# A change to a kernel

A Trainium2 kernel in Tile. Each change is traced through the code before it is run; then its result is given, and at the end why.

## The inputs

From the reference program:

~~~python
D_MODEL = 1024
BATCH = 1
SEQ = 512
DEPTH = 1
DEC_BATCH = 8
DEC_SEQ = 4
PAST_LEN = 2048
PAGE_SIZE = 128
RET_HEADS = 4
RET_DK = 128
RET_DV = 256
RET_CHUNK = 128
MLA_HEADS = 8
MLA_Q_LORA = 384
MLA_KV_LORA = 256
MLA_D_NOPE = 128
MLA_D_ROPE = 64
MLA_D_V = 128
MLA_Q_BLOCK = 128
N_MEM = 256
X_HEADS = 4
X_HD = 64
N_BRANCH = 3
D_FF = -(-8 * D_MODEL // (3 * 256)) * 256
ROPE_BASE = 10000.0
RMS_EPS = 1e-6
IN_SIZES = (RET_HEADS * RET_DK, RET_HEADS * RET_DK, RET_HEADS * RET_DV, RET_HEADS * RET_DV,
            MLA_Q_LORA, MLA_KV_LORA, MLA_D_ROPE, X_HEADS * X_HD, N_BRANCH * D_MODEL)
D_IN = (2 * RET_HEADS * RET_DK + 2 * RET_HEADS * RET_DV + MLA_Q_LORA + MLA_KV_LORA
        + MLA_D_ROPE + X_HEADS * X_HD + N_BRANCH * D_MODEL)
kernel_name = 'hybrid_retention_mla_memory_decoder_step'
~~~

The reference program's inputs, by name, type and shape:

~~~text
x_prompt: float32 [1, 512, 1024]
x_sample: float32 [8, 4, 1024]
mem_prompt: float32 [1, 256, 1024]
cache_ckv: float32 [1, 160, 128, 256]
cache_kpe: float32 [1, 160, 128, 64]
page_table: int32 [8, 16]
state_ret: float32 [1, 8, 4, 128, 256]
cache_mem_k: float32 [1, 8, 256, 4, 64]
cache_mem_v: float32 [1, 8, 256, 4, 64]
norm_mix_pre: float32 [1, 1024]
norm_mix_post: float32 [1, 1024]
norm_ffn_pre: float32 [1, 1024]
norm_ffn_post: float32 [1, 1024]
norm_mem: float32 [1, 1024]
norm_q_lat: float32 [1, 384]
norm_kv_lat: float32 [1, 256]
w_in: float32 [1, 1024, 7104]
w_uq: float32 [1, 384, 1536]
w_uk: float32 [1, 8, 256, 128]
w_uv: float32 [1, 8, 256, 128]
w_mem_k: float32 [1, 1024, 256]
w_mem_v: float32 [1, 1024, 256]
w_ret_o: float32 [1, 1024, 1024]
w_mla_o: float32 [1, 1024, 1024]
w_x_o: float32 [1, 256, 1024]
w_out: float32 [1, 1024, 1024]
w_ffn_gate: float32 [1, 1024, 2816]
w_ffn_up: float32 [1, 1024, 2816]
w_ffn_down: float32 [1, 2816, 1024]
~~~

## The kernel

This version passes the check below. Parts that the changes do not touch are left out, as marked.

~~~python
import numpy as np
from contextlib import ExitStack, nullcontext
import concourse.bass as bass
import concourse.tile as tile
from concourse import mybir
from concourse._compat import with_exitstack
F32 = mybir.dt.float32
F32R = mybir.dt.float32r
BF16 = mybir.dt.bfloat16
I32 = mybir.dt.int32
U32 = mybir.dt.uint32
AF = mybir.ActivationFunctionType
ALU = mybir.AluOpType
AX = mybir.AxisListType
PSUM = bass.MemoryType.PSUM
D = 1024
NP, NS, NT = 512, 32, 544
HALF = 272
HALVES = ((0, HALF), (HALF, NT))
RH, DK, DV = 4, 128, 256
MH, QL, KVL, DR = 8, 384, 256, 64
DB, DS, PAST, PG = 8, 4, 2048, 128
XH, XD, NM = 4, 64, 256
DFF = 2816
NF = DFF // 128
EPS = 1e-6
MSCALE = float((128 + 64) ** -0.5)
XSCALE = float(XD ** -0.5)
NEG = -1e30
G_PRE, G_POST, G_FPRE, G_FPOST, G_MEM, G_Q, G_KV = 0, 8, 16, 24, 32, 40, 43
T_RQ, T_RK, T_RV, T_RG, T_CQ, T_CKV, T_KPE, T_XQ, T_G = 0, 4, 8, 16, 24, 27, 29, 30, 32
def _lg():
    return np.log1p(-np.exp2(np.float32(-5.0) - np.arange(RH, dtype=np.float32))).astype(np.float32)
GAM128 = [float(np.exp(np.float32(128.0) * g)) for g in _lg()]
GAM4 = [float(np.exp(np.float32(4.0) * g)) for g in _lg()]
def host_constants():
    f = np.float32
    pos = np.concatenate([np.arange(NP), np.tile(PAST + np.arange(DS), DB)]).astype(f)
    def rope_tab(half):
        inv = np.power(10000.0, (-np.arange(half, dtype=f) / f(half)).astype(np.float64)).astype(f)
        ang = (pos[None, :] * inv[:, None]).astype(np.float64)
        c, s = np.cos(ang).astype(f), np.sin(ang).astype(f)
        rep = 128 // (2 * half)
        return np.tile(np.concatenate([c, c]), (rep, 1)), np.tile(np.concatenate([s, -s]), (rep, 1))
    cr, sr = rope_tab(64)
# ... lines 46 to 51 left out
    qdec = np.tile(np.stack([np.exp((i + 1) * g) for g in lg])[None], (128, 1, 1)).astype(f)
# ... lines 53 to 56 left out
    kdecs[:] = np.tile(np.stack([np.exp((3 - t) * g) * ks for g in lg], 1), (4, 1))
    same = (bt[:, None] // 4) == (bt[None, :] // 4)
    dt_ = t[None, :] - t[:, None]
    decs = np.zeros((128, RH, 32), f)
    decs[:] = np.tile(np.stack([np.where(same & (dt_ >= 0), np.exp(np.maximum(dt_, 0) * g), 0) * ks for g in lg], 1), (4, 1, 1))
    bmask = np.zeros((128, DB), f)
    bmask[:96] = np.tile((bt[:, None] // 4) == np.arange(8)[None, :], (3, 1))
# ... lines 64 to 72 left out
C_CM, C_DEC, C_QDEC, C_DECS, C_KDEC, C_KDECS, C_BM, C_SM, C_END = np.cumsum(
    [0, 128, 512, 512, 128, 4, 4, 8, 16]).tolist()
def blocks(w):
    k, n = w.shape
    return np.ascontiguousarray(w.reshape(k // 128, 128, n // 128, 128).transpose(2, 1, 0, 3)).reshape(n // 128, 128, k)
def host_layout(x_prompt, x_sample, mem_prompt, cache_ckv, cache_kpe, page_table, state_ret,
# ... lines 79 to 104 left out
    n["w_ukT"] = c(uk.reshape(2, 4, 256, 128).transpose(0, 3, 1, 2)).reshape(2, 128, 1024)
    pair = lambda a: a.reshape(4, 2, 2, 128, 128).transpose(0, 3, 2, 1, 4).reshape(4, 128, 512)
    n["w_ukv"] = c(np.concatenate([pair(uk), pair(w_uv[0])], 2))
    n["w_mk"] = blocks(w_mem_k[0])
    n["w_mv"] = c(w_mem_v[0].reshape(2, 4, 128, 256).transpose(0, 2, 1, 3)).reshape(2, 128, 1024)
# ... lines 110 to 112 left out
    n["w_out"] = blocks(w_out[0])
    n["w_fg"] = blocks(w_ffn_gate[0])
    n["w_fu"] = blocks(w_ffn_up[0])
    n["w_fd"] = blocks(w_ffn_down[0])
    n["tabs"], n["small"], n["ident"], n["pidx"] = host_constants()
    return n
OUTS = {"yT": (D, NT), "ckvT": (KVL, NT), "kpeT": (DR, NT), "ret_p": (RH, DK, DV),
# ... lines 120 to 126 left out
    kp, kv = cs(r["kpeT"])
    return (yp.reshape(1, NP, D), ys.reshape(DB, DS, D),
            cp.reshape(1, 1, NP, KVL), kp.reshape(1, 1, NP, DR),
            cv.reshape(1, DB, DS, KVL), kv.reshape(1, DB, DS, DR),
            r["ret_p"].reshape(1, 1, RH, DK, DV),
            c(r["ret_s"].reshape(RH, DK, DB, DV).transpose(2, 0, 1, 3)).reshape(1, DB, RH, DK, DV),
            c(r["mkT"].T).reshape(1, 1, NM, XH, XD), r["mv"].reshape(1, 1, NM, XH, XD))
@with_exitstack
def step(ctx: ExitStack, tc: tile.TileContext, I, O):
    nc = tc.nc
    V, S, G, PE, SY = nc.vector, nc.scalar, nc.gpsimd, nc.tensor, nc.sync
    live = []
    halfs = (slice(0, 64), slice(64, 128))
    AB = [4]
    SQB = [3]
    NA, FB = 4, 31
    WQ = [SY]
    RB = [5, 5, 4]
    def pool(name, side="left", bufs=1, **kw):
        live.append(tc.alloc_tile_pool(name=name, bufs=bufs, side=side, reuse_waits="tile", **kw))
        return live[-1]
    def free(*ps):
        for p in ps:
            live.remove(p)
            p.release()
    cst = pool("cst")
    ring = pool("ring")
    mm = pool("mm", space=PSUM)
    mmx = pool("mmx", space=PSUM)
    MX = [1, 0]
    def mm_tile(name):
        MX[1] += 1
        if MX[1] % (2 + MX[0]) < MX[0]:
            return mmx.tile([128, 512], F32, tag="mmx", name=name, bufs=MX[0])
        return mm.tile([128, 512], F32, tag="mm", name=name, bufs=2)
    def f32(ap):
        return ap.bitcast(F32)
    def wraw(src, n):
        raw = ring.tile([128, 512], F32, tag="wr", name="wr", bufs=RB[0])[:, :n]
        WQ[0].dma_start(raw, src)
        return raw
    def wload(src, n, lo=V):
        raw = wraw(src, n)
        wh = ring.tile([128, 512], F32R, tag="wh", name="wh", bufs=RB[1])[:, :n]
        wl = ring.tile([128, 512], F32R, tag="wl", name="wl", bufs=RB[2])[:, :n]
        S.copy(wh, raw)
        lo.tensor_tensor(wl, raw, f32(wh), op=ALU.subtract)
        return wh, wl
    def wk(src, lo=V):
        n = src.shape[1]
        return [(*wload(src[:, c:min(c + 512, n)], min(512, n - c), lo), 0, min(512, n - c) // 128) for c in range(0, n, 512)]
    done = []
    def dense(ws, xh, xl, evac, halves=HALVES, ps=None):
        if ps is None:
            ps = [mm_tile("mm") for _ in halves]
        nk = sum(k for _, _, _, k in ws)
        for p, (s, e) in zip(ps, halves):
            i = 0
            for wh, wl, off, kc in ws:
                for k in range(kc):
                    a = wh[:, off + 128 * k:off + 128 * k + 128]
                    b = wl[:, off + 128 * k:off + 128 * k + 128]
                    PE.matmul(p[:, :e - s], lhsT=a, rhs=xh[i][:, s:e], start=i == 0, stop=False)
                    PE.matmul(p[:, :e - s], lhsT=a, rhs=xl[i][:, s:e], start=False, stop=False)
                    done.append(PE.matmul(p[:, :e - s], lhsT=b, rhs=xh[i][:, s:e], start=False, stop=i == nk - 1))
                    i += 1
        for p, (s, e) in zip(ps, halves):
            evac(p[:, :e - s], s, e)
    def split(x, hi, lo):
        S.copy(hi, x)
        V.tensor_tensor(lo, x, f32(hi), op=ALU.subtract)
    def rsqrt(ss, n, width, out, mult=1.0):
        p = ss.shape[0]
        v = cst.tile([128, 8], F32, tag="rs_v", name="rs_v", bufs=4)[:p, :n]
        y = cst.tile([128, 8], F32, tag="rs_y", name="rs_y", bufs=4)[:p, :n]
        t = cst.tile([128, 8], F32, tag="rs_t", name="rs_t", bufs=4)[:p, :n]
        k = cst.tile([128, 8], I32, tag="rs_k", name="rs_k", bufs=4)[:p, :n]
        V.tensor_scalar(v, ss, mult / width, mult * EPS, op0=ALU.mult, op1=ALU.add)
        V.tensor_scalar(k, v.bitcast(I32), 1, None, op0=ALU.logical_shift_right)
        V.tensor_scalar(y.bitcast(I32), k, -1.0, float(0x5F3759DF), op0=ALU.mult, op1=ALU.add)
        for it in range(3):
            V.tensor_tensor(t, y, y, op=ALU.mult)
            V.scalar_tensor_tensor(t, t, -0.5, v, op0=ALU.mult, op1=ALU.mult)
            V.scalar_tensor_tensor(out if it == 2 else y, t, 1.5, y, op0=ALU.add, op1=ALU.mult)
    def together(first, loads):
        for d in loads:
            tc.add_manual_dep(first.ins, d.ins.name,
                              mybir.DependencyInfo(mybir.DependencyClass.Sync, mybir.DependencyReason.DATA), reason="together")
    ident = cst.tile([128, 128], F32, tag="ident", name="ident")
    gains = cst.tile([128, 45], F32, tag="gains", name="gains")
    ones = cst.tile([128, 1], F32, tag="ones", name="ones")
    SY.dma_start(gains, I["gains"])
    V.memset(ones, 1.0)
    def gain(c):
        return gains[:, c:c + 1]
    def col_stats(at, sq, halves, width, out=None, r=None, r0=None, tag="at", bufs=None):
        bl = []
        for i, (s, e) in enumerate(halves):
            o = s
            while o < e:
                c = min(128, e - o)
                st = min(o, halves[-1][1] - 128)
                bl.append((st, o - st, o - s, c, i))
                o += c
        ps = at.tile([128, 512], F32, tag=tag, name="st", bufs=bufs or AB[0])
        for j, b in enumerate(bl):
            for i, q in enumerate(sq):
                PE.matmul(ps[:, j:j + 1], lhsT=q[:, b[0]:b[0] + 128], rhs=ones, start=i == 0, stop=i == len(sq) - 1)
        nb = len(bl)
        if r is None:
            r = cst.tile([128, 8], F32, tag="rs_r", name="rs_r", bufs=4)
        if r0 is None:
            rsqrt(ps[:, :nb], nb, width, r[:, :nb])
        else:
            f = cst.tile([128, 8], F32, tag="rs_f", name="rs_f", bufs=2)
            V.tensor_tensor(f[:, :nb], ps[:, :nb], r0[:, :nb], op=ALU.mult)
            V.tensor_tensor(f[:, :nb], f[:, :nb], r0[:, :nb], op=ALU.mult)
            rsqrt(f[:, :nb], nb, width, r[:, :nb])
            V.tensor_tensor(r[:, :nb], r[:, :nb], r0[:, :nb], op=ALU.mult)
        pbs = []
        for i, (s, e) in enumerate(halves):
            pb = at.tile([128, 512], F32, tag=tag, name="sb", bufs=bufs or AB[0])
            for j, (_, r0, o, c, h) in enumerate(bl):
                if h == i:
                    PE.matmul(pb[:, o:o + c], lhsT=r[:, j:j + 1].to_broadcast([128, 128]),
                              rhs=ident[:, r0:r0 + c], start=True, stop=True)
            pbs.append(pb[:, :e - s])
            if out is not None:
                (S.copy if i else V.tensor_copy)(out[:, s:e], pb[:, :e - s])
        return r, pbs
    big = pool("big")
    latp = pool("latp")
    small = latp.tile([128, C_END], F32, tag="small", name="small")
    def slot(name, dt=F32):
        return big.tile([128, NT], dt, tag="big", name=name, bufs=41)
    xp = pool("xp", "right")
    at = pool("at0", "right", space=PSUM)
    AB[0] = 2
    def at_tile(name):
        return at.tile([128, 512], F32, tag="at", name=name, bufs=AB[0])
    def sq_tile(name):
        return at.tile([128, 512], F32, tag="sq", name=name, bufs=SQB[0])
    first = {}
    cqw = []
    uh, ul = [], []
    xs = slot("xs")
    for k in range(8):
        x = xp.tile([128, NT], F32, tag="x", name="x", bufs=8)
        SY.dma_start(x, I["xT"][128 * k:128 * k + 128, :])
        h = slot("uh", F32R)
        l = slot("ul", F32R)
        V.tensor_scalar(h, x, gain(G_PRE + k), None, op0=ALU.mult)
        V.scalar_tensor_tensor(l, x, gain(G_PRE + k), f32(h), op0=ALU.mult, op1=ALU.subtract)
        if k == 0:
            S.square(xs, x)
        else:
            sq = xp.tile([128, NT], F32, tag="sq", name="sq", bufs=7)
            S.square(sq, x)
            G.tensor_tensor(xs, xs, sq, op=ALU.add)
        uh.append(h)
        ul.append(l)
        if k < 2:
            cqw.append(wload(I["w_in"][T_CQ][:, 512 * k:512 * k + 512], 512))
            first[T_CQ] = [(*w, 0, 4) for w in cqw]
        if k == 3:
            first[T_CQ + 1] = wk(I["w_in"][T_CQ + 1], G)
    SY.dma_start(ident, I["ident"])
    first[T_CQ + 2] = wk(I["w_in"][T_CQ + 2], G)
    tabs = latp.tile([128, 2, NT], F32, tag="tabs", name="tabs")
    cosP, sinP = tabs[:, 0, :], tabs[:, 1, :]
    rtab = [slot("rtab") for _ in range(2)]
    R1 = slot("R1")
    r1 = cst.tile([128, 8], F32, tag="r1", name="r1")
    def slot512(name, dt=F32):
        return slot(name, dt)[:, :512]
    free(xp)
    keep = pool("keep", "right")
    mk = keep.tile([128, 2, NM], F32, tag="mk", name="mk")
    mv = keep.tile([128, 2, NM], F32, tag="mv", name="mv")
    qla = keep.tile([128, 2, DB, MH, DS], F32, tag="qla", name="qla")
    qpz = [keep.tile([128, DB, MH // 2, 2, DS], F32, tag="qpz", name="qpz", bufs=2) for _ in range(2)]
    retp = pool("retp", "right")
    def w_in(t, evac, ps=None):
        dense(first.pop(t) if t in first else wk(I["w_in"][t]), uh, ul, evac, ps=ps)
    def tmp_tile(name, tag):
        return retp.tile([128, HALF], F32, tag=tag, name=name, bufs=2)
    def rope_evac(cos, sin, quarter, dst):
        def evac(p, s, e):
            n = e - s
            a = tmp_tile("rp_a", "rp_a")
            b = tmp_tile("rp_b", "rp_b")
            for o in range(0, 128, 2 * quarter):
                lo, hi = slice(o, o + quarter), slice(o + quarter, o + 2 * quarter)
                V.tensor_tensor(b[lo, :n], p[hi, :], sin[hi, s:e], op=ALU.mult)
                V.tensor_tensor(b[hi, :n], p[lo, :], sin[lo, s:e], op=ALU.mult)
            V.tensor_tensor(a[:, :n], p, cos[:, s:e], op=ALU.mult)
            G.tensor_tensor(dst[:, s:e], a[:, :n], b[:, :n], op=ALU.add)
        return evac
    def scale_evac(dst):
        def evac(p, s, e):
            V.tensor_tensor(dst[:, s:e], p, R1[:, s:e], op=ALU.mult)
        return evac
    cqh = [latp.tile([128, NP], F32R, tag="cqh", name="cqh", bufs=3) for _ in range(3)]
    cql = [latp.tile([128, NP], F32R, tag="cql", name="cql", bufs=3) for _ in range(3)]
    cqS = latp.tile([128, 3, NS], F32, tag="cqS", name="cqS")
    ckh = [latp.tile([128, NP], F32R, tag="ckh", name="ckh", bufs=2) for _ in range(2)]
    ckl = [latp.tile([128, NP], F32R, tag="ckl", name="ckl", bufs=2) for _ in range(2)]
    ckS = latp.tile([128, 2, NS], F32, tag="ckS", name="ckS")
    kpS = latp.tile([128, NS], F32, tag="kpS", name="kpS")
    kph = latp.tile([128, NP], F32R, tag="kph", name="kph")
    kpz = [latp.tile([128, NP], F32R, tag="kpz", name="kpz", bufs=2) for _ in range(2)]
    def latent_project(t0, n):
        raw, ss = [], slot("lss")
        for i in range(n):
            r_ = slot("lraw")
            sq = ss if i == 0 else slot("lsq")
            def evac(p, s, e):
                S.copy(r_[:, s:e], p)
                S.square(sq[:, s:e], p)
            w_in(t0 + i, evac, [sq_tile("mm"), sq_tile("mm")] if t0 + i == T_CQ + 1 else None)
# ... lines 347 to 350 left out
    def latent_stats(ss, width):
        rb = slot("lrb")
        col_stats(at, [ss], HALVES, width, rb, None, r1)
        return rb
    def latent_norm(raw, rb, g0, done):
        for i, x in enumerate(raw):
            V.scalar_tensor_tensor(x, x, gain(g0 + i), rb, op0=ALU.mult, op1=ALU.mult)
            done(i, x)
    def cq_done(i, x):
        split(x[:, :NP], cqh[i], cql[i])
        G.tensor_copy(cqS[:, i, :], x[:, NP:])
    def ckv_done(i, x):
        SY.dma_start(O["ckvT"][128 * i:128 * i + 128, :], x)
        split(x[:, :NP], ckh[i], ckl[i])
        G.tensor_copy(ckS[:, i, :], x[:, NP:])
# ... lines 366 to 375 left out
        G.tensor_tensor(rtab[j], rtab[j], R1, op=ALU.mult)
# ... lines 377 to 392 left out
    def sample_q(c2, j):
        w = [slot("wuq")[:, :384] for _ in range(2)]
        for i in range(2):
            SY.dma_start(w[i], I["w_uq"][2 * c2 + i][:, 384 * j:384 * j + 384])
        pq = sq_tile("pq")
        for k in range(3):
            for i in range(2):
                r = 32 * (2 * c2 + i)
                PE.matmul(pq[r:r + 32, :128], lhsT=cqS[:, k, :], rhs=w[i][:, 128 * k:128 * k + 128],
                          start=k == 0, stop=k == 2, tile_position=(0, r))
        rows = slice(64 * c2, 64 * c2 + 64)
        S.copy(qts[rows, 128 * j:128 * j + 128], pq[rows, :128])
    def sample_t():
        pq = sq_tile("pqT")
        for j in range(3):
            PE.transpose(pq[:, 128 * j:128 * j + 128], qts[:, 128 * j:128 * j + 128], ident)
        S.copy(qn.rearrange("p (c j) t -> p j c t", j=2), pq[:, :256].rearrange("p (j c t) -> p j c t", j=2, c=4))
        S.copy(qp.rearrange("p c t -> p (c t)"), pq[:, 256:384])
    def sample_pe():
        ra = retp.tile([128, 4, NS], F32, tag="ra", name="ra")
        rb = retp.tile([128, 4, NS], F32, tag="rb", name="rb")
# ... lines 414 to 418 left out
        G.tensor_tensor(qp, ra, rb, op=ALU.add)
# ... lines 420 to 442 left out
    at = pool("at1", "right", space=PSUM)
    AB[0], SQB[0] = 4, 1
    oh, ol = [], []
    sgS = retp.tile([128, RH, 2, NS], F32, tag="sgS", name="sgS")
    orS = retp.tile([128, DV], F32, tag="orS", name="orS")
    qm = retp.tile([128, RH, 288], F32, tag="qm", name="qm")
    G.memset(qm, 0.0)
    sm = retp.tile([128, NS], F32, tag="sm", name="sm")
    vtS = retp.tile([128, DV], F32, tag="vtS", name="vtS")
    kst, vst = [], []
    NEW = slice(96, 128)
# ... lines 454 to 473 left out
    def memory_kv(mrb, mr):
        for n in range(2):
            def evac(p, s, e):
                V.tensor_tensor(mk[:, n], p, mrb, op=ALU.mult)
            dense(wk(I["w_mk"][n]), mnh, mnl, evac, ((0, NM),))
# ... lines 479 to 493 left out
    def silu_evac(dst):
        def evac(p, s, e):
            z = tmp_tile("z", "rp_a")
            t = tmp_tile("zt", "rp_b")
            n = e - s
            V.tensor_tensor(z[:, :n], p, R1[:, s:e], op=ALU.mult)
            S.activation(t[:, :n], z[:, :n], AF.Tanh, scale=0.5)
            V.scalar_tensor_tensor(dst[:, s:e], t[:, :n], 1.0, z[:, :n], op0=ALU.add, op1=ALU.mult)
        return evac
    def gate_evac(dst):
        def evac(p, s, e):
            z = tmp_tile("gz", "rp_a")[:, :e - s]
            V.tensor_tensor(z, p, R1[:, s:e], op=ALU.mult)
            S.activation(dst[:, s:e], z, AF.Tanh, scale=0.5)
        return evac
    gA = []
    SH = (1, 2)
    def step_(h):
        if h in SH and steps:
            steps.pop(0)()
# ... lines 514 to 537 left out
        for b2 in range(DB // 2):
# ... lines 539 to 565 left out
    for h in range(RH):
        oh += [slot("oh", F32R) for _ in range(2)]
        ol += [slot("ol", F32R) for _ in range(2)]
        qT = retp.tile([128, NT], F32, tag="qT", name="qT", bufs=2)
        kT = retp.tile([128, NT], F32, tag="kT", name="kT", bufs=2)
# ... lines 571 to 573 left out
        vT = [retp.tile([128, NT], F32, tag="vT", name="vT", bufs=2) for _ in range(2)]
# ... lines 575 to 596 left out
        kd = retp.tile([128, 4, 128], F32, tag="kd", name="kd")
        S.mul(kd, pk, small[:, C_KDEC + h:C_KDEC + h + 1])
        vt = retp.tile([128, 4, DV], F32, tag="vt", name="vt")
# ... lines 600 to 606 left out
        kst.append(retp.tile([96, 128], F32R, tag="kst", name="kst", bufs=4))
        vst.append(retp.tile([96, DV], F32R, tag="vst", name="vst", bufs=4))
# ... lines 609 to 612 left out
        for c2 in range(2):
            pu = at_tile("pu").rearrange("p (c e) -> p c e", c=2)
            for c in range(2):
                cc = 2 * c2 + c
                PE.matmul(pu[:, c, :], lhsT=kd[:, cc, :], rhs=vt[:, cc, :], start=True, stop=True)
                s_ = retp.tile([128, DV], F32, tag="state", name="state", bufs=4)
# ... lines 619 to 624 left out
        ssq = retp.tile([128, 4], F32, tag="ssq", name="ssq", bufs=2)
        rr = retp.tile([128, 4], F32, tag="rr", name="rr", bufs=2)
        on = retp.tile([128, 4, DV], F32, tag="on", name="on", bufs=1)
# ... lines 628 to 640 left out
        sg = [retp.tile([128, NT], F32, tag="sg", name="sg", bufs=2) for _ in range(2)]
# ... lines 642 to 659 left out
    ssqS = retp.tile([128, 1], F32, tag="ssqS", name="ssqS")
    rrS = retp.tile([128, 1], F32, tag="rrS", name="rrS")
    onS = retp.tile([128, DV], F32, tag="onS", name="onS")
    S.activation(onS, orS, AF.Square, accum_out=ssqS)
    rsqrt(ssqS, 1, DV, rrS, 4.0)
    V.tensor_scalar(onS, orS, rrS, None, op0=ALU.mult)
# ... lines 666 to 668 left out
    ogS = retp.tile([128, 2, RH, NS], F32, tag="ogS", name="ogS")
# ... lines 670 to 674 left out
    at = pool("at1", "right", space=PSUM)
    sa = pool("sa", "right", space=PSUM)
    AB[0] = 2
    def sa_tile(name):
        return sa.tile([128, 512], F32, tag="sa", name=name, bufs=3)
    gp = pool("gp", "right")
    def gate_evac(dst):
        def evac(p, s, e):
            z = gp.tile([128, HALF], F32, tag="gz", name="gz", bufs=2)[:, :e - s]
            V.tensor_tensor(z, p, R1[:, s:e], op=ALU.mult)
            S.activation(dst[:, s:e], z, AF.Tanh, scale=0.5)
        return evac
    acc, gB = [], []
    gts_a = list(gA)
    def gate_a():
        t = gp.tile([128, NT], F32, tag="gt", name="gt", bufs=2)
        w_in(T_G + len(gts_a), gate_evac(t))
        gts_a.append(t)
    def branch_a(n):
        t = gts_a[n]
        a = slot("acc")
        def evac(p, s, e):
            V.scalar_tensor_tensor(a[:, s:e], t[:, s:e], 1.0, p, op0=ALU.add, op1=ALU.mult)
        dense(wk(I["w_ret_o"][n]), oh, ol, evac)
        acc.append(a)
# ... lines 700 to 705 left out
    pidx = smp.tile([128, 2], I32, tag="pidx", name="pidx")
    SY.dma_start(pidx, I["pidx"])
    ptk = smp.tile([128, DB * 16], I32, tag="ptk", name="ptk")
    SY.dma_start(ptk, I["ptab"].rearrange("b g -> (b g)").unsqueeze(0).to_broadcast([128, DB * 16]))
    ixk = smp.tile([128, DB * 16], U32, tag="ixk", name="ixk")
    ixv = smp.tile([128, DB * 8], U32, tag="ixv", name="ixv")
    V.tensor_scalar(ixk, ptk, 128.0, None, op0=ALU.mult)
# ... lines 713 to 719 left out
    olT = smp.tile([128, 2, MH, DB, DS], F32, tag="olT", name="olT")
    omS = latp.tile([128, MH, NS], F32, tag="omS", name="omS")
    paged = []
    def gate_b(n):
        t = slot("gB")
        w_in(T_G + 8 + n, gate_evac(t))
        gB.append(t)
# ... lines 727 to 730 left out
        units.append(lambda n=n: branch_a(n))
    gts = [None] * 8
    def gate_c(n):
        t = gts[n] = slot("gc") if n in (0, 1, 7) else xtp.tile([128, NT], F32, tag="gc", name="gc", bufs=5)
        w_in(T_G + 16 + n, gate_evac(t))
# ... lines 736 to 740 left out
    def deal(lead, size):
        need = ahead + int(share * blocks_[0])
        blocks_[0] += size
        while len(done) < need:
            units.pop(0)()
        if need > ahead:
            tc.add_manual_dep(lead.ins, done[need - 1].ins.name,
                              mybir.DependencyInfo(mybir.DependencyClass.NoSync, mybir.DependencyReason.SCHED_ONLY), reason="dealt")
    for g in range(2):
# ... lines 750 to 752 left out
        cn = smS.tile([16, KVL], F32, tag="cn", name="cn")
        S.copy(cn, pn[:16, :KVL])
        sc = smS.tile([128, PAST + 16], F32, tag="sc", name="sc", bufs=1)
        mx = smS.tile([128, 5], F32, tag="mx", name="mx", bufs=2)
        for c2 in range(4):
            ps = sa_tile("ps_sc")
            for c in range(2):
                kt, loads = [], []
                for b in range(4):
                    k_ = smS.tile([128, 2, 320], F32, tag="kt", name="kt", bufs=12)
# ... lines 763 to 799 left out
        nm = smS.tile([128, 3], F32, tag="nm", name="nm", bufs=2)
        V.reduce_max(nm[:, 0:1], mx, axis=AX.X)
        V.tensor_scalar(nm[:, 0:1], nm[:, 0:1], -MSCALE, None, op0=ALU.mult)
        S.activation(sc, sc, AF.Exp, bias=nm[:, 0:1], scale=MSCALE, accum_out=nm[:, 1:2])
# ... lines 804 to 807 left out
        pnS = smS.tile([16, 128], F32, tag="pnS", name="pnS")
        S.copy(pnS, pn[:16, :128])
        po = sa.tile([128, 512], F32, tag="sa", name="po", bufs=3)
        PE.matmul(po[:, :KVL], lhsT=pnS, rhs=cn, start=True, stop=False)
        for c in range(8):
            vt, loads = [], []
            pT = smS.tile([128, 264], F32, tag="pT", name="pT", bufs=3)
            pg = pT[0:1, 256:258].bitcast(I32)
            for b in range(4):
                v_ = smS.tile([128, 2, KVL], F32, tag="kt", name="vt_", bufs=12)
# ... lines 818 to 839 left out
        ols = smS.tile([128, KVL], F32, tag="ols", name="ols", bufs=1)
# ... lines 841 to 856 left out
    oms = smS.tile([128, 256], F32, tag="pT", name="oms", bufs=3)
# ... lines 858 to 864 left out
    at = pool("at2", "right", space=PSUM)
    gp = pool("gp2", "right")
    xtp = pool("xtp", "right")
    def ax_tile(tag, bufs=1):
        return at.tile([128, 512], F32, tag=tag, name=tag, bufs=bufs)
    XB = {"smk": ("kv", 4), "smv": ("kv", 4), "xp": ("xp", 3), "pTx": ("pTx", 4)}
    def xt(name):
        tag, bufs = XB.get(name, ("xm", 2))
        return xtp.tile([128, 512], F32, tag=tag, name=name, bufs=bufs)
# ... lines 874 to 878 left out
    def softmax2(p3, dst, scale):
        st = cst.tile([128, 8], F32, tag="sm2", name="sm2", bufs=4)
        V.reduce_max(st[:, 0:2], p3, axis=AX.X)
        V.tensor_scalar(st[:, 2:4], st[:, 0:2], -scale, None, op0=ALU.mult)
        for u in range(2):
            S.activation(dst[:, u], p3[:, u], AF.Exp, bias=st[:, 2 + u:3 + u], scale=scale, accum_out=st[:, 4 + u:5 + u])
        V.reciprocal(st[:, 6:8], st[:, 4:6])
        for u in range(2):
            V.tensor_scalar(dst[:, u], dst[:, u], st[:, 6 + u:7 + u], None, op0=ALU.mult)
# ... lines 888 to 939 left out
    for hp in range(2):
        pts = []
        for hh in range(2):
            rows, other = halfs[hh], halfs[1 - hh]
            kl = xtp.tile([128, NM], F32R, tag="xkl", name="xkl", bufs=2)
            kh = xtp.tile([128, NM], F32R, tag="xkh", name="xkh", bufs=2)
            qs = xtp.tile([128, NP], F32R, tag="xqs", name="xqs", bufs=2)
# ... lines 947 to 953 left out
            for q2 in range(2):
                p = ax_tile("xs", 2).rearrange("p (u m) -> p u m", u=2)
                for u in range(2):
                    q0 = 128 * (2 * q2 + u)
                    PE.matmul(p[:, u], lhsT=qs[:, q0:q0 + 128], rhs=kh, start=True, stop=False)
                    PE.matmul(p[:, u], lhsT=qs[:, q0:q0 + 128], rhs=kl, start=False, stop=True)
                pr = xt("xp").rearrange("p (u m) -> p u m", u=2)
                softmax2(p, pr, XSCALE)
# ... lines 962 to 977 left out
    for n in range(8):
        t = gts[n]
        if n % 2 == 0:
            wh, wl = wload(I["w_x_o"][n // 4][:, 512 * (n // 2 % 2):512 * (n // 2 % 2) + 512], 512)
        def evac(p, s, e):
            z = gp.tile([128, HALF], F32, tag="gz", name="gm", bufs=2)[:, :e - s]
            V.scalar_tensor_tensor(z, t[:, s:e], 1.0, p, op0=ALU.add, op1=ALU.mult)
            G.tensor_tensor(acc[n][:, s:e], acc[n][:, s:e], z, op=ALU.add)
        dense([(wh, wl, 256 * (n % 2), 2)], oxh, oxl, evac)
    free(xtp, gp, keep, at, mmx)
    MX[0] = 0
    at = pool("at4", "right", space=PSUM)
    prm = pool("prm", "right")
    omh = [slot("omh", F32R) for _ in range(MH)]
# ... lines 992 to 995 left out
    idr = prm.tile([128, 128], BF16, tag="idr", name="idr")
    cmr = prm.tile([128, 128], BF16, tag="cmr", name="cmr")
    V.tensor_copy(idr, ident)
    V.tensor_copy(cmr, small[:, C_CM:C_CM + 128])
    def p512(name, tag, bufs, dt=F32R, rows=128):
        return prm.tile([rows, 512], dt, tag=tag, name=name, bufs=bufs)
    def prepare(c):
        qh, ql, qs, kh, kl = [], [], [], [], []
        lo = G if c else V
        for hh in range(2):
            a, b = p512("qh", "qh", 3), p512("ql", "ql", 3)
            dense(wk(I["w_uq"][c][:, 384 * hh:384 * hh + 384], lo), cqh, cql, lambda p, s, e: split(p, a, b), full)
            qh.append(a)
            ql.append(b)
        def evac(p, s, e):
            a, b = slot512("ra"), slot512("rb")
            x, eng = (slot512("rx"), G) if c else (p, V)
            if c:
                S.copy(x, p)
            for o in (0, 64):
                l_, h_ = slice(o, o + 32), slice(o + 32, o + 64)
                for d, r in ((l_, h_), (h_, l_)):
                    eng.tensor_tensor(b[d], x[r], sinP[r, :NP], op=ALU.mult)
            V.tensor_tensor(a, p, cosP[:, :NP], op=ALU.mult)
            G.tensor_tensor(a, a, b, op=ALU.add)
            for hh in range(2):
                rows, other = halfs[hh], halfs[1 - hh]
                q_ = slot512("qs", F32R)
                S.copy(q_[rows], a[rows])
                V.tensor_tensor(q_[other], a[rows], f32(q_[rows]), op=ALU.subtract)
                qs.append(q_)
        dense(wk(I["w_uq"][c][:, 768:], lo), cqh, cql, evac, full)
        wh, wl = wload(I["w_ukv"][c][:, :512], 512, lo)
        for hh in range(2):
            a, b = p512("kh", "kh", 3), p512("kl", "kl", 3)
            p = mm_tile("pk")
            i = 0
            for l in range(2):
                o = 256 * l + 128 * hh
                for w, x in ((wh, ckh), (wh, ckl), (wl, ckh)):
                    PE.matmul(p, lhsT=w[:, o:o + 128], rhs=x[l], start=i == 0, stop=i == 5)
                    i += 1
            split(p, a, b)
            kh.append(a)
            kl.append(b)
        wh, wl = wload(I["w_ukv"][c][:, 512:], 512, lo)
        vh, vl = [[p512(v, v, 3).rearrange("p (k d) -> p k d", k=4) for _ in range(2)] for v in ("vh", "vl")]
        for k2 in range(2):
            p = mm_tile("pv")
            for k in range(2):
                kb = 2 * k2 + k
                i = 0
                for l in range(2):
                    o = 256 * l
                    for x, w in ((ckh, wh), (ckl, wh), (ckh, wl)):
                        PE.matmul(p[:, 256 * k:256 * k + 256], lhsT=x[l][:, 128 * kb:128 * kb + 128], rhs=w[:, o:o + 256],
                                  start=i == 0, stop=i == 5)
# ... lines 1053 to 1057 left out
    def attend(c, qh, ql, qs, kh, kl, vh, vl):
        for hh in range(2):
            po = at.tile([128, 512], F32, tag="ato", name="pvo", bufs=1)
            for q2 in range(2):
                pth, ptl = pts[q2]
                for u in range(2):
                    qb = 2 * q2 + u
                    n = 128 * (qb + 1)
                    q_ = slice(128 * qb, n)
                    p = at.tile([128, 512], F32, tag="ats", name="ps_s", bufs=3)
                    PE.matmul(p[:, :n], lhsT=qh[hh][:, q_], rhs=kh[hh][:, :n], start=True, stop=False)
                    PE.matmul(p[:, :n], lhsT=qh[hh][:, q_], rhs=kl[hh][:, :n], start=False, stop=False)
                    PE.matmul(p[:, :n], lhsT=ql[hh][:, q_], rhs=kh[hh][:, :n], start=False, stop=False)
                    PE.matmul(p[:, :n], lhsT=qs[hh][:, q_], rhs=kph[:, :n], start=False, stop=False)
                    PE.matmul(p[:, :n], lhsT=qs[hh][:, q_], rhs=kpz[hh][:, :n], start=False, stop=False)
                    PE.matmul(p[:, q_], lhsT=idr, rhs=cmr, start=False, stop=True)
                    st = cst.tile([128, 8], F32, tag="sm2", name="sm2", bufs=4)
                    V.reduce_max(st[:, 0:1], p[:, :n], axis=AX.X)
                    V.tensor_scalar(st[:, 1:2], st[:, 0:1], -MSCALE, None, op0=ALU.mult)
                    pr = p512("pr", "pr", 3, F32)
                    S.activation(pr[:, :n], p[:, :n], AF.Exp, bias=st[:, 1:2], scale=MSCALE, accum_out=st[:, 2:3])
                    V.reciprocal(st[:, 3:4], st[:, 2:3])
                    V.tensor_scalar(pr[:, :n], pr[:, :n], st[:, 3:4], None, op0=ALU.mult)
                    pt = at.tile([128, 4, 128], F32, tag="att", name="ptm", bufs=2)
                    for kb in range(qb + 1):
                        PE.transpose(pt[:, kb, :], pr[:, 128 * kb:128 * kb + 128], ident)
                    w_ = slice(128 * u, 128 * u + 128)
                    split(pt[:, :qb + 1], pth[:, :qb + 1, w_], ptl[:, :qb + 1, w_])
                for kb in range(2 * q2 + 2):
                    c0 = 128 if kb == 2 * q2 + 1 else 0
                    o = po[:, 256 * q2 + c0:256 * q2 + 256]
                    for a, b in ((vh, pth), (vh, ptl), (vl, pth)):
                        PE.matmul(o, lhsT=a[hh][:, kb, :], rhs=b[:, kb, c0:], start=kb == 0 and a is vh and b is pth,
                                  stop=kb == 2 * q2 + 1 and a is vl)
            split(po, omh[2 * c + hh][:, :NP], oml[2 * c + hh][:, :NP])
    pts = [[prm.tile([128, 2 * q2 + 2, 256], F32R, tag=f"pt{q2}", name="pt", bufs=2) for _ in range(2)] for q2 in range(2)]
# ... lines 1094 to 1099 left out
    NE, HE = 4, 6
    for n in range(NE):
        def evac(p, s, e):
            z = slot("mz")[:, :e - s]
            V.scalar_tensor_tensor(z, gB[n][:, s:e], 1.0, p, op0=ALU.add, op1=ALU.mult)
            G.tensor_tensor(acc[n][:, s:e], acc[n][:, s:e], z, op=ALU.add)
        dense(wk(I["w_mla_o"][n][:, :128 * HE], G), omh, oml, evac)
    free(prm, at, latp)
    mmx = pool("mmx", space=PSUM)
    AB[0], MX[0] = 2, 3
    at = pool("at5", "right", space=PSUM)
    ffn = pool("ffn")
    A, B = ((HALVES[0],), (HALVES[1],))
    def fslot(name, dt=F32):
        return ffn.tile([128, NT], dt, tag="ffn", name=name, bufs=FB)
    def htile(name, bufs=3):
        return ffn.tile([128, HALF], F32, tag=name, name=name, bufs=bufs)
    def wslots(src, alloc, lo=V):
        ws = []
        for c in range(0, src.shape[1], 512):
            n = min(512, src.shape[1] - c)
            raw = wraw(src[:, c:c + n], n)
            wh, wl = alloc("wsh", F32R)[:, :n], alloc("wsl", F32R)[:, :n]
            S.copy(wh, raw)
            lo.tensor_tensor(wl, raw, f32(wh), op=ALU.subtract)
            ws.append((wh, wl, 0, n // 128))
        return ws
    mh, ml, wo = [None] * 8, [None] * 8, []
    for i, n in enumerate((4, 0, 5, 1, 6, 2, 7, 3)):
        a, b = mh[n], ml[n] = slot("mh", F32R), slot("ml", F32R)
        def evac(p, s, e):
            m = htile("m_a")
            V.scalar_tensor_tensor(m, gB[n][:, s:e], 1.0, p, op0=ALU.add, op1=ALU.mult)
            V.tensor_tensor(m, m, acc[n][:, s:e], op=ALU.add)
            S.mul(a[:, s:e], m, 0.5)
            V.scalar_tensor_tensor(b[:, s:e], m, 0.5, f32(a[:, s:e]), op0=ALU.mult, op1=ALU.subtract)
        h0 = HE if n < NE else 0
        dense(wk(I["w_mla_o"][n][:, 128 * h0:]), omh[h0:], oml[h0:], evac)
        wo.append(wslots(I["w_out"][i], fslot if i < 7 else slot, G if i % 2 else V))
    def normed_evac(dst, ss, n, g0, last=None):
        def evac(p, s, e):
            if n == 0:
                S.square(ss[:, s:e], p)
            elif last is not None:
                S.square(last[:, s:e], p)
            else:
                q = htile("m_q")
                S.square(q, p)
                V.tensor_tensor(ss[:, s:e], ss[:, s:e], q, op=ALU.add)
            S.mul(dst[n][:, s:e], p, gain(g0 + n))
        return evac
    hres = [slot("h") for _ in range(8)]
    fh, fl = [fslot("fh", F32R) for _ in range(8)], [fslot("fl", F32R) for _ in range(8)]
    ss1, ss2, R2 = slot("ss1"), slot("ss2"), slot("R2")
    def residual(half):
        (s, e), = half
        _, (rb,) = col_stats(at, [ss1], half, D)
        for n in range(8):
            x = htile("xr", 4)
            SY.dma_start(x, I["xT"][128 * n:128 * n + 128, s:e])
            t = hres[n][:, s:e]
            V.tensor_tensor(t, t, rb, op=ALU.mult)
            (G if n % 2 else V).tensor_tensor(t, t, x, op=ALU.add)
            S.mul(fh[n][:, s:e], t, gain(G_FPRE + n))
            V.scalar_tensor_tensor(fl[n][:, s:e], t, gain(G_FPRE + n), f32(fh[n][:, s:e]), op0=ALU.mult, op1=ALU.subtract)
            if n == 0:
                S.square(ss2[:, s:e], t)
            else:
                q = htile("r_q", 2)
                S.square(q, t)
                G.tensor_tensor(ss2[:, s:e], ss2[:, s:e], q, op=ALU.add)
        col_stats(at, [ss2], half, D, R2, tag="at2", bufs=1)
    dh, dl = [], []
    gz = {}
    def gate_up(j, ws, half, up):
        def gevac(p, s, e):
            z = htile("m_z", 2)
            V.tensor_tensor(z, p, R2[:, s:e], op=ALU.mult)
            t = htile("m_a")
            S.activation(t, z, AF.Tanh, scale=0.5)
            g_ = htile("m_g", 4)
            V.scalar_tensor_tensor(g_, t, 1.0, z, op0=ALU.add, op1=ALU.mult)
            G.tensor_tensor(g_, g_, R2[:, s:e], op=ALU.mult)
            gz[j, s] = g_
        def uevac(p, s, e):
            t = htile("m_q")
            V.tensor_tensor(t, gz[j, s], p, op=ALU.mult)
            S.mul(dh[j][:, s:e], t, 0.5)
            V.scalar_tensor_tensor(dl[j][:, s:e], t, 0.5, f32(dh[j][:, s:e]), op0=ALU.mult, op1=ALU.subtract)
        dense(ws, fh, fl, uevac if up else gevac, half)
    def d_slots(alloc):
        dh.append(alloc("dh", F32R))
        dl.append(alloc("dl", F32R))
    for n in range(8):
        dense(wo[n], mh, ml, normed_evac(hres, ss1, n, G_POST), A)
    first_ = [(0, up, wslots(I["w_fu" if up else "w_fg"][0], slot)) for up in range(2)]
    residual(A)
    for n in range(8):
        dense(wo[n], mh, ml, normed_evac(hres, ss1, n, G_POST), B)
    residual(B)
    for j in range(1, NA):
        for up in range(2):
            src = I["w_fu" if up else "w_fg"][j]
            first_.append((j, up, wslots(src, slot) if j < NA - 1 else wk(src)))
    for j in range(NA):
        d_slots(fslot)
    for half in (A, B):
        for j, up, ws in first_:
            gate_up(j, ws, half, up)
    for j in range(NA, NF):
        d_slots(slot if j < NA + 15 else fslot)
        gate_up(j, wk(I["w_fg"][j]), HALVES, 0)
        gate_up(j, wk(I["w_fu"][j]), HALVES, 1)
    yb = [fslot("yb") for _ in range(8)]
    ss3, ss4, rb3 = fslot("ss3"), fslot("ss4"), fslot("rb3")
    yT = O["yT"].rearrange("(k p) t -> p k t", p=128)
    def output(half):
        (s, e), = half
        _, (rb,) = col_stats(at, [ss3, ss4] if half is B else [ss3], half, D)
        for k in range(4):
            if k == 1:
                S.copy(rb3[:, s:e], rb)
            o = fslot("yo").rearrange("p (u t) -> p u t", u=2)
            for u in range(2):
                n = 2 * k + u
                t = yb[n][:, s:e]
                eng = G if n in (5, 7) else V
                eng.tensor_tensor(t, t, rb3[:, s:e] if eng is G else rb, op=ALU.mult)
                eng.tensor_tensor(o[:, u], t, hres[n][:, s:e], op=ALU.add)
            SY.dma_start(yT[:, 2 * k:2 * k + 2, s:e], o)
    for n in range(6):
        dense(wk(I["w_fd"][n]), dh, dl, normed_evac(yb, ss3, n, G_FPOST))
    for half in (A, B):
        for n in range(6, 8):
            dense(wk(I["w_fd"][n]), dh, dl, normed_evac(yb, ss3, n, G_FPOST, ss4 if n == 7 and half is B else None), half)
        output(half)
    free(*live[::-1])
def kernel(**inputs):
    import concourse.bacc as bacc
    from concourse.bass_utils import run_bass_kernel_spmd
    arrays = host_layout(**{k: np.asarray(v) for k, v in inputs.items()})
    nc = bacc.Bacc("TRN2", target_bir_lowering=False, num_devices=1, dynamic_dma_scratch_size=8192)
    ins = {k: nc.dram_tensor(k, a.shape, mybir.dt.from_np(a.dtype), kind="ExternalInput").ap() for k, a in arrays.items()}
    outs = {k: nc.dram_tensor(k, s, F32, kind="ExternalOutput").ap() for k, s in OUTS.items()}
    with tile.TileContext(nc, schedule_with_timeline_sim=True) as tc:
        step(tc, ins, outs)
    r = run_bass_kernel_spmd(nc, [arrays], core_ids=[0])
    return host_outputs(r.results[0])
~~~

## The check

Each version is built for the chip and then run in the instruction-level simulator with its race detector on. The run must end, and the outputs must be finite and agree with the reference within bounds. A version can fail by a data race, a semaphore race, a deadlock, NaN or inf, wrong values, a read of memory that it has not written, or a refusal by the build. The simulator fills memory that was never written with NaN and refuses most reads of bytes that still belong to an earlier tile. Tile gives a tile its slot at its first write; tiles of one tag take their slots in the order in which the code first writes them, while other ready work may be reordered; a deadlock over slots is found when the kernel is built. The race detector takes semaphore waits and drains, with what follows from them, as order. Queue order serves between TensorE's matmuls and transposes, except in the row-tile case below; on another engine it does not order a compute instruction's write after an earlier compute instruction's read, whatever the distance. It also counts as data races, when nothing orders them, two engines on one PSUM bank and 32-partition quadrant, reads included; two matmuls from different row tiles of one tiling mode into one bank and quadrant; and two Pool instructions in which different Q7 cores both read or both write the same 16 partitions, the cores being counted from each operand's start partition. A wait on an engine's compute instruction covers its earlier compute instructions. Most reads of SBUF or PSUM bytes last written under another tensor's name are refused, padding included.

## Change 1, to the kernel above

~~~diff
--- before.py
+++ after.py
@@ -1149,8 +1149,15 @@
             S.mul(dst[n][:, s:e], p, gain(g0 + n))
         return evac
     hres = [slot("h") for _ in range(8)]
-    fh, fl = [fslot("fh", F32R) for _ in range(8)], [fslot("fl", F32R) for _ in range(8)]
-    ss1, ss2, R2 = slot("ss1"), slot("ss2"), slot("R2")
+    fn = [fslot("fn") for _ in range(8)]
+    ss1, ss2 = slot("ss1"), slot("ss2")
+    forms = {}
+    def form(name, i, x):
+        t = fslot(name, F32R)
+        hi, lo = t[:, :HALF], t[:, HALF:]
+        S.copy(hi, x)
+        V.tensor_tensor(lo, x, f32(hi), op=ALU.subtract)
+        forms[name, i] = hi, lo
     def residual(half):
         (s, e), = half
         _, (rb,) = col_stats(at, [ss1], half, D)
@@ -1160,36 +1167,108 @@
             t = hres[n][:, s:e]
             V.tensor_tensor(t, t, rb, op=ALU.mult)
             (G if n % 2 else V).tensor_tensor(t, t, x, op=ALU.add)
-            S.mul(fh[n][:, s:e], t, gain(G_FPRE + n))
-            V.scalar_tensor_tensor(fl[n][:, s:e], t, gain(G_FPRE + n), f32(fh[n][:, s:e]), op0=ALU.mult, op1=ALU.subtract)
             if n == 0:
                 S.square(ss2[:, s:e], t)
             else:
                 q = htile("r_q", 2)
                 S.square(q, t)
                 G.tensor_tensor(ss2[:, s:e], ss2[:, s:e], q, op=ALU.add)
-        col_stats(at, [ss2], half, D, R2, tag="at2", bufs=1)
+        _, (rb,) = col_stats(at, [ss2], half, D, tag="at2", bufs=1)
+        for n in range(8):
+            V.scalar_tensor_tensor(fn[n][:, s:e], hres[n][:, s:e], gain(G_FPRE + n), rb, op0=ALU.mult, op1=ALU.mult)
+            form(f"f{1 + n // 4}{1 if half is A else 2}", n % 4, fn[n][:, s:e])
+    def sums():
+        (a0, a1), = A
+        (b0, b1), = B
+        for i in range(4):
+            f11, f12 = fn[i][:, a0:a1], fn[i][:, b0:b1]
+            f21, f22 = fn[i + 4][:, a0:a1], fn[i + 4][:, b0:b1]
+            t1, t2, t3, t4 = [htile("xr", 4) for _ in range(4)]
+            G.tensor_tensor(t3, f22, f12, op=ALU.subtract)
+            form("t3", i, t3)
+            G.tensor_tensor(t1, f12, f11, op=ALU.subtract)
+            V.tensor_tensor(t2, f22, t1, op=ALU.subtract)
+            form("t2", i, t2)
+            V.tensor_tensor(t4, f21, t2, op=ALU.subtract)
+            form("t4", i, t4)
+            form("t1", i, t1)
     dh, dl = [], []
     gz = {}
+    def gate_out(key, z):
+        t = htile("m_a")
+        S.activation(t, z, AF.Tanh, scale=0.5)
+        g_ = gz[key] = htile("m_g", 6)
+        V.scalar_tensor_tensor(g_, t, 1.0, z, op0=ALU.add, op1=ALU.mult)
+    def up_out(key, u):
+        j, s = key
+        t = htile("m_q")
+        V.tensor_tensor(t, gz[key], u, op=ALU.mult)
+        o = slice(s, s + HALF)
+        S.mul(dh[j][:, o], t, 0.5)
+        V.scalar_tensor_tensor(dl[j][:, o], t, 0.5, f32(dh[j][:, o]), op0=ALU.mult, op1=ALU.subtract)
+    def product(p, w, x, first, i0=0, last=True):
+        wh, wl = w
+        for i in range(4):
+            a, b = wh[:, 128 * i:128 * i + 128], wl[:, 128 * i:128 * i + 128]
+            xh, xl = forms[x, i]
+            PE.matmul(p, lhsT=a, rhs=xh, start=first and i == 0, stop=False)
+            PE.matmul(p, lhsT=a, rhs=xl, start=False, stop=False)
+            PE.matmul(p, lhsT=b, rhs=xh, start=False, stop=last and i == 3)
     def gate_up(j, ws, half, up):
-        def gevac(p, s, e):
-            z = htile("m_z", 2)
-            V.tensor_tensor(z, p, R2[:, s:e], op=ALU.mult)
-            t = htile("m_a")
-            S.activation(t, z, AF.Tanh, scale=0.5)
-            g_ = htile("m_g", 4)
-            V.scalar_tensor_tensor(g_, t, 1.0, z, op0=ALU.add, op1=ALU.mult)
-            G.tensor_tensor(g_, g_, R2[:, s:e], op=ALU.mult)
-            gz[j, s] = g_
-        def uevac(p, s, e):
-            t = htile("m_q")
-            V.tensor_tensor(t, gz[j, s], p, op=ALU.mult)
-            S.mul(dh[j][:, s:e], t, 0.5)
-            V.scalar_tensor_tensor(dl[j][:, s:e], t, 0.5, f32(dh[j][:, s:e]), op0=ALU.mult, op1=ALU.subtract)
-        dense(ws, fh, fl, uevac if up else gevac, half)
-    def d_slots(alloc):
-        dh.append(alloc("dh", F32R))
-        dl.append(alloc("dl", F32R))
+        (s, _), = half
+        h = 1 if half is A else 2
+        p = mm_tile("mm")[:, :HALF]
+        for c, w in enumerate(ws):
+            product(p, w[:2], f"f{1 + c}{h}", c == 0, last=c == 1)
+        (up_out if up else gate_out)((j, s), p)
+    def pair(src, j, up):
+        out = up_out if up else gate_out
+        a11, a21, a22 = wraw(src[j][:, :512], 512), wraw(src[j + 1][:, :512], 512), wraw(src[j + 1][:, 512:], 512)
+        a12 = wraw(src[j][:, 512:], 512)
+        def hl(x):
+            wh = ring.tile([128, 512], F32R, tag="wh", name="wh", bufs=RB[1])
+            wl = ring.tile([128, 512], F32R, tag="wl", name="wl", bufs=RB[2])
+            S.copy(wh, x)
+            V.tensor_tensor(wl, x, f32(wh), op=ALU.subtract)
+            return wh, wl
+        def comb(x, y, op):
+            t = slot512("ws")
+            G.tensor_tensor(t, x, y, op=op)
+            return t
+        def keep_(p, name):
+            t = htile(name, 2)
+            S.copy(t, p)
+            return t
+        b1, b2, b3 = [mm_tile(n)[:, :HALF] for n in ("b1", "b2", "b3")]
+        product(b1, hl(a11), "f11", True)
+        p1 = keep_(b1, "p1")
+        s3 = comb(a11, a21, ALU.subtract)
+        product(b2, hl(s3), "t3", True)
+        p7 = keep_(b2, "p7")
+        s1 = comb(a21, a22, ALU.add)
+        s2 = comb(s1, a11, ALU.subtract)
+        product(b1, hl(s2), "t2", False)
+        u2 = keep_(b1, "u2")
+        product(b2, hl(a22), "t4", False)
+        z = htile("m_z", 3)
+        V.tensor_tensor(z, b2, u2, op=ALU.add)
+        out((j + 1, 0), z)
+        product(b1, hl(s1), "t1", False)
+        u4 = keep_(b1, "u4")
+        z = htile("m_y", 2)
+        G.tensor_tensor(z, u4, p7, op=ALU.add)
+        out((j + 1, HALF), z)
+        product(b3, hl(a12), "f21", True)
+        z = htile("m_z", 3)
+        V.tensor_tensor(z, b3, p1, op=ALU.add)
+        out((j, 0), z)
+        s4 = comb(a12, s2, ALU.subtract)
+        product(b1, hl(s4), "f22", False)
+        out((j, HALF), b1)
+    def d_slots(alloc, n=1):
+        for _ in range(n):
+            dh.append(alloc("dh", F32R))
+            dl.append(alloc("dl", F32R))
     for n in range(8):
         dense(wo[n], mh, ml, normed_evac(hres, ss1, n, G_POST), A)
     first_ = [(0, up, wslots(I["w_fu" if up else "w_fg"][0], slot)) for up in range(2)]
@@ -1202,15 +1281,39 @@
             src = I["w_fu" if up else "w_fg"][j]
             first_.append((j, up, wslots(src, slot) if j < NA - 1 else wk(src)))
     for j in range(NA):
-        d_slots(fslot)
-    for half in (A, B):
-        for j, up, ws in first_:
-            gate_up(j, ws, half, up)
-    for j in range(NA, NF):
-        d_slots(slot if j < NA + 15 else fslot)
-        gate_up(j, wk(I["w_fg"][j]), HALVES, 0)
-        gate_up(j, wk(I["w_fu"][j]), HALVES, 1)
-    yb = [fslot("yb") for _ in range(8)]
+        d_slots(slot)
+    for j, up, ws in first_:
+        gate_up(j, ws, A, up)
+    sums()
+    for j, up, ws in first_:
+        gate_up(j, ws, B, up)
+    NB = 12
+    def pairs(j0, j1):
+        for j in range(j0, j1, 2):
+            d_slots(slot if len(dh) % 4 else fslot, 2)
+            pair(I["w_fg"], j, 0)
+            pair(I["w_fu"], j, 1)
+    pairs(NA, NB)
+    yb = [slot("yb") for _ in range(8)]
+    for n in range(8):
+        def evac(p, s, e):
+            S.copy(yb[n][:, s:e], p)
+        dense(wk(I["w_fd"][n][:, :128 * NB]), dh, dl, evac)
+    pairs(NB, NF)
+    def y_evac(n, last=None):
+        def evac(p, s, e):
+            t = yb[n][:, s:e]
+            V.tensor_tensor(t, t, p, op=ALU.add)
+            if n == 0:
+                S.square(ss3[:, s:e], t)
+            elif last is not None:
+                S.square(last[:, s:e], t)
+            else:
+                q = htile("m_q")
+                S.square(q, t)
+                V.tensor_tensor(ss3[:, s:e], ss3[:, s:e], q, op=ALU.add)
+            S.mul(t, t, gain(G_FPOST + n))
+        return evac
     ss3, ss4, rb3 = fslot("ss3"), fslot("ss4"), fslot("rb3")
     yT = O["yT"].rearrange("(k p) t -> p k t", p=128)
     def output(half):
@@ -1228,10 +1331,10 @@
                 eng.tensor_tensor(o[:, u], t, hres[n][:, s:e], op=ALU.add)
             SY.dma_start(yT[:, 2 * k:2 * k + 2, s:e], o)
     for n in range(6):
-        dense(wk(I["w_fd"][n]), dh, dl, normed_evac(yb, ss3, n, G_FPOST))
+        dense(wk(I["w_fd"][n][:, 128 * NB:]), dh[NB:], dl[NB:], y_evac(n))
     for half in (A, B):
         for n in range(6, 8):
-            dense(wk(I["w_fd"][n]), dh, dl, normed_evac(yb, ss3, n, G_FPOST, ss4 if n == 7 and half is B else None), half)
+            dense(wk(I["w_fd"][n][:, 128 * NB:]), dh[NB:], dl[NB:], y_evac(n, ss4 if n == 7 and half is B else None), half)
         output(half)
     free(*live[::-1])
 def kernel(**inputs):
~~~

### Trace

1. The hunks in order.
   - Setup: `fh`, `fl` and `R2` go. `fn` (8 `fslot`), `forms` and `form` arrive, one `fslot` per form with hi and lo halves.
   - `residual`: keeps the second `rb` in PSUM (tag `at2`), writes `fn` and the forms `f11`, `f21`, `f12`, `f22`. `sums` writes forms `t1` to `t4` through `xr`.
   - `gate_out`, `up_out`, `product`, `gate_up`: evacuations split out. `m_g` goes from 4 to 6, `m_z` from 2 to 3.
   - `pair`: seven products over three PSUM tiles, new tags `p1`, `p7`, `u2`, `u4`, `m_y`, and `ws` in `big`.
   - Main sequence: `dh`/`dl` placement, `NB = 12`, `pairs`, `yb` moved to `slot`, partial `w_fd`.
   - Tail: `y_evac`, the second part of `w_fd`.

2. Algebra of `pair`. With a11, a12 from row j and a21, a22 from row j+1, the code has s1=a21+a22, s2=s1-a11, s3=a11-a21, s4=a12-s2. On the input side t1=f12-f11, t2=f22-t1, t3=f22-f12, t4=f21-t2.
   - C11 = `b3`+`p1` = a12·f21 + a11·f11.
   - C21 = `b2`+`u2` = s3·t3 + a22·t4 + a11·f11 + s2·t2. This is Winograd's form, with the sign of t4 reversed and therefore added.
   - C22 = `u4`+`p7`, and C12 = `b1` after adding s4·f22.
   
   All four keys (`(j + 1, 0)`, `(j + 1, HALF)`, `(j, 0)`, `(j, HALF)`) match. The values are right.

3. Can `b1` continue after a `stop=True`? `product(b1, hl(s2), "t2", False)` issues `start=False`. The Trainium skill's PSUM page states that `last_mm` has no observable effect and that bits stay set until the next `first_mm` in that bank. Each `mm_tile` has its own bank, so `b2`'s start cannot clear `b1`. On the hardware bits the accumulation holds. `S.copy(t, p)` reads between two accumulations, and Tile orders the next matmul after that read.

4. `rb` from `at2` with `bufs=1`. `st` is read by `rsqrt` before `sb` is first written, since `pb` needs `r`. The eight `V.scalar_tensor_tensor(fn[n]..., rb, ...)` read one PSUM operand each, which is legal on VectorE. The GpSimd operands in `sums` and `pair` (`f22`, `a11`, `u4`, `p7`) are all SBUF. Closed.

5. Space in the last phase, in bytes per partition.
   - `ring`: 14 × 2048 = 28672, at the printed `RB`.
   - `big`: 41 × 2176 = 89216.
   - `ffn` slots: 31 × 2176 = 67456.
   - `htile` tags now: m_a 3, m_q 3, xr 4, r_q 2, m_z 3, m_g 6, m_y 2, p1, p7, u2, u4 2 each = 31 × 1088 = 33728 (18 before).
   - `cst`, as printed: about 1600.
   
   The sum is 220672. The active 224 KiB less the kernel's `dynamic_dma_scratch_size=8192` is 221184. It fits by a few hundred bytes on printed lines. Left-out lines could add `cst` tiles or alter `RB`, which cannot be judged.

6. Tag `ffn` (31 slots) while `wo` is live. `wo` has 7 × 4 = 28 there, so 3 are free. `residual(A)` first-writes fn0, f11_0, fn1 and then waits for `wo[0]`, which half B's dense releases. That dense needs `mm` banks, `m_q`, `hres` and `ss1`, none of which waits on the blocked write. It drains. After `residual(B)`: `fn` 8 + 16 forms = 24.

7. `sums` in the same tag. Each iteration adds 4 forms and lets `fn[i]`, `fn[i+4]` go. Live before i=0,1,2,3: 24, 26, 28, 30. At i=3: t3 makes 31; t1's subtraction frees fn3, t2 takes it; t4's subtraction frees fn7, t4 takes it; t1's form would be the 32nd. Does that stick? `f12` is read only by `gate_up(..., B, up)`, and that needs no new `ffn` slot, since its `dh` are in `big` now. So `f12`'s four tiles go free and the form gets its slot. Left: f11, f21, f22, t1, t2, t3, t4, 7 × 4 = 28 held, 3 free.

8. `big` at that point: `hres` 8, `first_` j=0,1,2 at 8 each = 24, `dh`/`dl` for j<4 = 8. That is 40 of 41, with `ss1`, `ss2` released after `residual(B)`. The first 24 drain after half B. Fits.

9. Now `pairs(NA, NB)`: `d_slots(slot if len(dh) % 4 else fslot, 2)`. At j=4, `len(dh)` is 4 and 4 % 4 = 0, so `fslot` is chosen and two rows give `dh[4]`, `dl[4]`, `dh[5]`, `dl[5]`: four tiles in `ffn`. Free there: 3. At j=6, `slot`; at j=8, `fslot` again, four more; at j=10, `slot`. Demand in the first part is 28 + 8 = 36 against `FB` = 31.

10. Which write sticks? In the `up` pair for j=4, `up_out((5, 0), z)` first-writes `dh[5]` and `dl[5]`, and `(5, HALF)` uses the same tiles. `up_out((4, 0), z)` writes `dh[4]`, filling slot 31, and then `V.scalar_tensor_tensor(dl[j][:, o], ...)` for `dl[4]` has no slot.

11. Can any `ffn` tile be released first?
    - `dh[5]`, `dl[5]`, `dh[4]` are read by the partial `w_fd` dense, whose sum runs over all 12 rows, `dl[4]` included.
    - The 28 forms are read by every pair to j=20. Could those pairs run ahead of the blocked write? Pair 8's `dh[9]` is a later `ffn` tile and stands behind `dl[4]`. `m_q` has 3 buffers: one is kept by `dl[4]`, and further `up_out` calls keep the others, so pair 8 cannot finish its evacuations.
    - Its last `b1` is then never evacuated. `m_g` has 6: pair 8's unread gates and pair 10's four fill it, so pair 12's gates stop too, and their PSUM tiles stay. With 5 banks (`mm` 2, `mmx` 3) the matmuls of pair 20 are never reached.
    
    So no form is released and nothing frees a slot: a cycle over slots.

12. Was one of the 28 counted twice? `form` allocates one `fslot` per (name, i), both halves inside it. `product` uses "f11", "t3", "t2", "t4", "t1", "f21", "f22", each with i in 0..3. The count stands, and the diff leaves `NA, FB = 4, 31` alone.

13. Remaining places. `y_evac` adds the second part to `yb`, written earlier by `S.copy`, then applies the gain after squaring, as `normed_evac` did. The `w_fd` split 0..12 and 12..22 matches `dh[NB:]`. These would be right if reached.

14. Weighing. The slot cycle at `dl[4]` follows from printed counts on every schedule and is found when the kernel is built. The tight space sum of step 5 is a rival, being only possible through unseen lines. The forecast is a deadlock over `ffn` slots.

Verdict before the run: it deadlocks (chance of passing: 7 in 100).

### Result

The version deadlocked.

~~~text
DeadlockException: Deadlock detected!
Tile dl_12015 (needed by I-12317, InstTensorScalarPtr from kernel.py::1208) is waiting for a slot of tag 'ffn' of pool 'ffn' (bufs=31); all of that tag's slots are held by dh_12014, dh_12016, dl_12017, f11_10993, f11_10997, f11_11001, f11_11005, f21_11009, f21_11013, f21_11017, f21_11021, f22_11375, f22_11379, f22_11383, f22_11387, t1_11719, t1_11739, t1_11759, t1_11779, t2_11712, t2_11732, t2_11752, t2_11772, t3_11707, t3_11727, t3_11747, t3_11767, t4_11716, t4_11736, t4_11756, t4_11776.
Tile m_q_12944 (needed by I-12945, InstTensorTensor from kernel.py::1205) is waiting for a slot of tag 'm_q' (without tag= or offset=, a tile's tag is its name) of pool 'ffn' (bufs=3); all of that tag's slots are held by m_q_12314, m_q_12336, m_q_12920.
Tile m_g_13155 (needed by I-13156, InstTensorScalarPtr from kernel.py::1201) is waiting for a slot of tag 'm_g' (without tag= or offset=, a tile's tag is its name) of pool 'ffn' (bufs=6); all of that tag's slots are held by m_g_12785, m_g_12807, m_g_12829, m_g_13087, m_g_13111, m_g_13133.
Tile wr_13426 (needed by I-13427, InstDMACopy from kernel.py::166) is waiting for a slot of tag 'wr' (without tag= or offset=, a tile's tag is its name) of pool 'ring' (bufs=5); all of that tag's slots are held by wr_13163, wr_13326, wr_13332, wr_13338, wr_13420.
If the tiles on a line above must be live at the same time, raise bufs= for their tag or give some of them another tag.
  line 1347, in kernel: with tile.TileContext(nc, schedule_with_timeline_sim=True) as tc:
~~~

## Why change 1 failed

Another version passed the same check. Against the failing version (the hunks that bear on the fault; 2 others are left out):

~~~diff
--- before.py
+++ after.py
@@ -139,7 +139,7 @@
     halfs = (slice(0, 64), slice(64, 128))
     AB = [4]
     SQB = [3]
-    NA, FB = 4, 31
+    NA, FB = 4, 34
     WQ = [SY]
     RB = [5, 5, 4]
     def pool(name, side="left", bufs=1, **kw):
@@ -1162,7 +1162,7 @@
         (s, e), = half
         _, (rb,) = col_stats(at, [ss1], half, D)
         for n in range(8):
-            x = htile("xr", 4)
+            x = htile("xr", 8)
             SY.dma_start(x, I["xT"][128 * n:128 * n + 128, s:e])
             t = hres[n][:, s:e]
             V.tensor_tensor(t, t, rb, op=ALU.mult)
@@ -1170,7 +1170,7 @@
             if n == 0:
                 S.square(ss2[:, s:e], t)
             else:
-                q = htile("r_q", 2)
+                q = htile("m_q")
                 S.square(q, t)
                 G.tensor_tensor(ss2[:, s:e], ss2[:, s:e], q, op=ALU.add)
         _, (rb,) = col_stats(at, [ss2], half, D, tag="at2", bufs=1)
@@ -1183,7 +1183,7 @@
         for i in range(4):
             f11, f12 = fn[i][:, a0:a1], fn[i][:, b0:b1]
             f21, f22 = fn[i + 4][:, a0:a1], fn[i + 4][:, b0:b1]
-            t1, t2, t3, t4 = [htile("xr", 4) for _ in range(4)]
+            t1, t2, t3, t4 = [htile("xr", 8) for _ in range(4)]
             G.tensor_tensor(t3, f22, f12, op=ALU.subtract)
             form("t3", i, t3)
             G.tensor_tensor(t1, f12, f11, op=ALU.subtract)
@@ -1236,24 +1236,24 @@
             G.tensor_tensor(t, x, y, op=op)
             return t
         def keep_(p, name):
-            t = htile(name, 2)
+            t = ffn.tile([128, HALF], F32, tag="xr", name=name, bufs=8)
             S.copy(t, p)
             return t
         b1, b2, b3 = [mm_tile(n)[:, :HALF] for n in ("b1", "b2", "b3")]
-        product(b1, hl(a11), "f11", True)
+        product(b1, hl(a11), "f11", True, skip=True)
         p1 = keep_(b1, "p1")
         s3 = comb(a11, a21, ALU.subtract)
-        product(b2, hl(s3), "t3", True)
+        product(b2, hl(s3), "t3", True, skip=True)
         p7 = keep_(b2, "p7")
         s1 = comb(a21, a22, ALU.add)
         s2 = comb(s1, a11, ALU.subtract)
-        product(b1, hl(s2), "t2", False)
+        product(b1, hl(s2), "t2", False, skip=True)
         u2 = keep_(b1, "u2")
-        product(b2, hl(a22), "t4", False)
+        product(b2, hl(a22), "t4", False, skip=True)
         z = htile("m_z", 3)
         V.tensor_tensor(z, b2, u2, op=ALU.add)
         out((j + 1, 0), z)
-        product(b1, hl(s1), "t1", False)
+        product(b1, hl(s1), "t1", False, skip=True)
         u4 = keep_(b1, "u4")
         z = htile("m_y", 2)
         G.tensor_tensor(z, u4, p7, op=ALU.add)
@@ -1290,7 +1290,7 @@
     NB = 12
     def pairs(j0, j1):
         for j in range(j0, j1, 2):
-            d_slots(slot if len(dh) % 4 else fslot, 2)
+            d_slots(slot if j > j0 else fslot, 2)
             pair(I["w_fg"], j, 0)
             pair(I["w_fu"], j, 1)
     pairs(NA, NB)
~~~

`d_slots(slot if len(dh) % 4 else fslot, 2)` sends rows 4, 5 and 8, 9 to tag `ffn`, where `FB` is 31. When the pairs begin, that tag already holds 28 forms: `f11`, `f21`, `f22` and `t1` to `t4`, four each. Every later pair reads them.

In the first `up` pair the writes go `dh[5]`, `dl[5]`, then `dh[4]`. That makes 31, and `dl[4]` has no slot; it is `dl_12015` in the message, and the holders are exactly those 28 plus `dh_12014`, `dh_12016`, `dl_12017`.

The three row tiles wait for the partial `w_fd` dense, which also reads `dl[4]`. The forms wait for the last pair, which the blocked `m_q`, `m_g` and `wr` tiles keep from being reached. The deciding rule is in the message: all slots of a tag held by tiles that cannot be released.

The repair cures it. `FB` becomes 34, and `slot if j > j0 else fslot` places only one pair per `pairs` call in `ffn`: 28 + 4 = 32. Either alone falls short: 32 against 31, or 36 against 34. The three slots (6528 bytes per partition) are paid for by `r_q` joining `m_q` and `p1`, `p7`, `u2`, `u4` joining `xr`, grown to 8: six fewer 1088-byte tiles.

On a chip. The build stops while the instructions are being ordered, so no program exists and nothing reaches a chip.

The trace in hindsight. Step 10 decided it: `dl[4]` "has no slot", on the 28-form count of step 7; the message prints those holders.

Step 11 has two false counts. "one is kept by `dl[4]`": its two halves keep two, `m_q_12314` and `m_q_12336`. "pair 10's four fill it, so pair 12's gates stop too": three and three fill the six, likely pair 8's and pair 10's, and the waiting `m_g_13155` is likely pair 10's fourth. The cycle stands.

Step 5 rested on left-out lines, as it said; the result does not report a space refusal. Step 3 argued from the hardware bits and Tile's order; the passing version also gives `skip=True` to the five products on `b1` and `b2` that its hunk shows, and what `product` does with it is in a hunk left out. Whether they pass the check without it is not shown, since this build stopped first.

To carry over. When tiles kept for a whole phase move into a counted tag, add them to every output tile the loop places in that tag before the first release, and compare the sum with `bufs`.
